# A change to a kernel

A Trainium2 kernel in raw Bass. Each change is traced through the code before it is run; then its result is given, and at the end why.

## The inputs

From the reference program:

~~~python
D_MODEL = 1024
BATCH = 1
SEQ = 128
DEPTH = 2
DEC_BATCH = 1
DEC_SEQ = 256
PAST_LEN = 128
GRID_W = 64
N_MOD = 9
FFN_HIDDEN = 2816
NORM_EPS = 1e-6
GLA_HEADS = 6
GLA_DK = 32
GLA_DV = 64
GLA_QK = GLA_HEADS * GLA_DK
GLA_WIDTH = GLA_HEADS * GLA_DV
GLA_RANK = 16
GLA_TAU = 16.0
GLA_CHUNK = 64
GLA_COLS = 2 * GLA_QK + 2 * GLA_WIDTH + 2 * GLA_RANK
HY_WIDTH = 256
HY_BANDS = 16
HY_EMB = 1 + 2 * HY_BANDS
HY_HIDDEN = 64
HY_CONV_W = 3
HY_TARGET = 1e-2
HY_FAST = 0.3
HY_SLOW = 1.5
HY_COLS = 3 * HY_WIDTH
RW_HEADS = 6
RW_N = 64
RW_WIDTH = RW_HEADS * RW_N
RW_DECAY_RANK = 32
RW_AAA_RANK = 32
RW_GATE_RANK = 64
RW_LN_EPS = 64e-5
RW_COLS = 3 * RW_WIDTH + 2 * RW_DECAY_RANK + RW_AAA_RANK + RW_GATE_RANK
MIX_WIDTH = GLA_WIDTH + HY_WIDTH + RW_WIDTH
IN_COLS = GLA_COLS + HY_COLS + RW_COLS
kernel_name = 'hymba_gla_hyena_rwkv7_flow_backbone_step'
~~~

The reference program's inputs, by name, type and shape:

~~~text
x_prompt: float32 [1, 128, 1024]
x_sample: float32 [1, 256, 1024]
state_gla: float32 [1, 2, 2, 6, 32, 64]
state_rwkv: float32 [1, 2, 2, 6, 64, 64]
c: float32 [1, 1024]
c_ctx: float32 [1024]
ada_w: float32 [2, 1024, 9216]
ada_b: float32 [2, 9216]
ffn1_norm: float32 [2, 1024]
ffn1_w_in: float32 [2, 1024, 5632]
ffn1_w_out: float32 [2, 2816, 1024]
mix_norm: float32 [2, 1024]
mix_w_in: float32 [2, 1024, 3264]
mix_w_out: float32 [2, 1024, 1024]
gla_alpha_w2: float32 [2, 2, 16, 192]
gla_alpha_b: float32 [2, 2, 192]
gla_norm: float32 [2, 64]
hy_conv_w: float32 [2, 3, 768]
hy_conv_b: float32 [2, 768]
hy_w1: float32 [2, 33, 64]
hy_b1: float32 [2, 64]
hy_w2: float32 [2, 64, 64]
hy_b2: float32 [2, 64]
hy_freq: float32 [2, 2, 64]
hy_w3: float32 [2, 64, 512]
hy_bias: float32 [2, 256]
rw_mu: float32 [2, 1312]
rw_w0: float32 [2, 2, 384]
rw_w2: float32 [2, 2, 32, 384]
rw_a0: float32 [2, 384]
rw_a2: float32 [2, 32, 384]
rw_g2: float32 [2, 64, 384]
rw_k_k: float32 [2, 384]
rw_k_a: float32 [2, 384]
rw_r_k: float32 [2, 6, 64]
rw_ln_w: float32 [2, 384]
rw_ln_b: float32 [2, 384]
ffn2_norm: float32 [2, 1024]
ffn2_w_in: float32 [2, 1024, 5632]
ffn2_w_out: float32 [2, 2816, 1024]
final_norm: float32 [1024]
~~~

## The kernel

This version passes the check below. Parts that the changes do not touch are left out, as marked.

~~~python
import math
from contextlib import ExitStack
import numpy as np
import concourse.bass as bass
from concourse import mybir
D_MODEL, DEPTH, N_MOD, FFN = 1024, 2, 9, 2816
CTX, LAT, GRID_W = 128, 256, 64
TOK = CTX + LAT
KT = D_MODEL // 128
C = 64
NCH = TOK // C
PADT = TOK + 4
# ... lines 13 to 32 left out
PAD_AT = (1, CTX + 3)
# ... lines 34 to 55 left out
class Steps:
    def __init__(self, names):
        self.names = names.split()
        self.at = 0
        assert len(set(self.names)) == len(self.names)
    def __getitem__(self, name):
        return self.names.index(name) + 1
    def step(self, name):
        assert self.names[self.at] == name, (self.names[self.at], name)
        self.at += 1
        return 1
def build(nc, x_in, cond, ada_w, ada_b, w1_in, w1_out, mix_in, mix_out, w2_in, w2_out, gains, final_gain, chan, lowrank_a,
# ... lines 68 to 73 left out
    def sb(scope, name, shape, dt=F32):
        names[0] += 1
        return scope.enter_context(nc.sbuf_tensor(f"{name}_{names[0]}", shape, dt))
    with stack:
# ... lines 78 to 92 left out
        PS = stack.enter_context(nc.psum_tensor("ps", [128, 8 * 512], F32))
        SEMS = [stack.enter_context(nc.semaphore(f"s{i}")) for i in range(24)]
        sem_range = range(min(s.num for s in SEMS), max(s.num for s in SEMS) + 1)
        assert len(sem_range) == len(SEMS)
        def cst(name, lo=0, hi=None, p0=0, p1=128):
            a, b = CONST[name]
            return CST[p0:p1, a + lo:(b if hi is None else a + hi)]
        def bank(b, n=512, p0=0, p1=128):
            return PS[p0:p1, b * 512:b * 512 + n]
        def chn(name, k=0, p0=0, p1=128):
            return CHN[p0:p1, CH[name] + k:CH[name] + k + 1]
        def mm(out, lhsT, rhs, start=True, stop=True):
            return nc.tensor.matmul(out, lhsT, rhs, start=start, stop=stop)
# ... lines 106 to 115 left out
        load_done, cond_done = SEMS[:2]
        with ExitStack() as scope, nc.Block() as block:
            CND = sb(scope, "cond", [128, KT, 2])
            @block.sync
            def _(sp):
                sp.dma_start(CND[:, :, :], cond).then_inc(cond_done, 16)
                sp.dma_start(X[:, :, :], x_in).then_inc(load_done, 16)
                sp.dma_start(CST[:, :], const).then_inc(load_done, 16)
                sp.dma_start(ADB[:, :], ada_b).then_inc(load_done, 16)
                sp.wait_ge(load_done, 48)
            @block.scalar
            def _(act):
                act.wait_ge(cond_done, 16)
                nc.scalar.activation(SCN[:, :, :], CND[:, :, :], ACT.Silu)
            @block.vector
            def _(dve):
                nc.vector.memset(EPS[:, 0:1], NORM_EPS)
                nc.vector.memset(EPS[:, 1:2], RW_LN_EPS)
        zero_semaphores()
        class Ada:
# ... lines 136 to 145 left out
            def products(self, pe, n):
                for i in range(self.at, min(self.at + n, self.groups * KT)):
                    g, kt, u = i // KT, i % KT, i // (KT // 2)
                    b = kt % (KT // 2)
                    if b == 0:
                        pe.wait_ge(self.raw_full[u % self.slots], 16 * (u // self.slots + 1))
                    last = mm(bank(self.banks[g], ADA_W, 0, 2), SCN[:, kt, :], self.RAW[:, u % self.slots, b * ADA_W:(b + 1) * ADA_W],
                              kt == 0, kt == KT - 1)
                    if b == KT // 2 - 1:
                        last.then_inc(self.used, 1)
                self.at = min(self.at + n, self.groups * KT)
            def row(self, act, g):
                act.wait_ge(self.used, 2 * g + 2)
                nc.scalar.activation(self.ROW[:, g, :], bank(self.banks[g], ADA_W, 0, 2), ACT.Copy).then_inc(self.row_done, 1)
# ... lines 160 to 172 left out
        def ada_stage(k, groups):
            with ExitStack() as scope, nc.Block() as block:
                ADA = Ada(scope, SEMS[0:9], 6, [g % 7 for g in range(groups)])
                @block.sync
                def _(sp):
                    ADA.load(sp, k * groups)
                @block.tensor
                def _(pe):
                    ADA.products(pe, groups * KT)
                    ADA.turn(pe, 7)
                @block.scalar
                def _(act):
                    for g in range(groups):
                        ADA.row(act, g)
                @block.vector
                def _(dve):
                    ADA.add_bias(dve, 7, k * groups, k * (groups * ADA_T) + 3 * KT)
# ... lines 190 to 200 left out
        def derived_parameters(dve, done):
# ... lines 202 to 204 left out
            nc.vector.tensor_scalar(DRV[:, 22:25], CHN[:, CH["k_a"]:CH["k_a"] + 3], -1.0, 1.0, ALU.mult, ALU.add).then_inc(done, 1)
        class Stream:
# ... lines 207 to 212 left out
            def load(self, sp, j, s, k, src, cols):
                if type(k) is not int or j + s * k >= 2:
                    sp.wait_ge(self.rest_ready, k * s + (j - 1))
                sp.dma_start(self.RAW[:, j % 2, 0:cols], src).then_inc(self.raw_full[j % 2], 16)
# ... lines 217 to 241 left out
        class Norm:
# ... lines 243 to 260 left out
            def heads(self, act):
                for dt in range(KT):
                    act.wait_ge(self.xn_done, 3 + dt)
                    nc.scalar.activation(HHI[:, dt, :], self.SQ[:, dt, :], ACT.Copy).then_inc(self.head_done, 1)
# ... lines 265 to 305 left out
                def _(sp):
                    if which == 0:
                        layer_parameters(sp, lay, par_done)
                    for u in range(g1):
                        W.load(sp, u, 2, 0, rows(w_mixo, lay * N_MIXO + u), 2048)
                    def in_pair(k, last):
                        for j in range(2):
                            W.load(sp, g1 + j, 2, k, rows(w_in, lay * N_IN + k * 2 + j), IN_COLS)
                    def out_quad(k, last):
                        for j in range(4):
                            W.load(sp, g2 + j, 4, k, rows(w_out, lay * N_OUT + k * 4 + j), OUT_COLS)
                    peeled(sp, N_IN // 2, in_pair)
                    peeled(sp, N_OUT // 4, out_quad)
# ... lines 319 to 425 left out
        def mix_in_stage(lay, P, PR):
            pb_done, pad_done = SEMS[11:13]
            with ExitStack() as scope, nc.Block() as block:
# ... lines 429 to 431 left out
                def _(sp):
                    W.load(sp, 0, 2, 0, rows(mix_in, lay * N_MIX), 2048)
                    W.load(sp, 1, 2, 0, rows(mix_in, lay * N_MIX + 1), 2048)
                    with sp.Fori(1, N_MIX // 2) as k:
                        for j in range(2):
                            W.load(sp, j, 2, k, rows(mix_in, lay * N_MIX + k * 2 + j), 2048)
                    W.load(sp, N_MIX - 1, 2, 0, rows(mix_in, lay * N_MIX + (N_MIX - 1)), 2048)
# ... lines 439 to 449 left out
                def _(act):
# ... lines 451 to 454 left out
                    def body(j, k, permuted):
# ... lines 456 to 458 left out
                        for t in range(2):
                            ps = bank(2 * j + t, TOK)
                            tile = k * 4 + (2 * j + t - (N_PLAIN if permuted else 0))
                            row = (PR if permuted else P)[:, ds(tile, 1), :].rearrange("p o t -> p (o t)")
                            nc.scalar.activation(row[:, PAD_AT[0]:PAD_AT[0] + CTX], ps[:, 0:CTX], ACT.Copy)
                            dst, src = row[:, PAD_AT[1]:PAD_AT[1] + LAT], ps[:, CTX:TOK]
                            if permuted:
                                dst = dst.rearrange("p (c r) -> p c r", r=LAT // GRID_W)
                                src = src.rearrange("p (r c) -> p c r", c=GRID_W)
# ... lines 468 to 471 left out
                def _(dve):
                    W.split_rest(dve, 0, 2, 0, 2048)
                    for at in (0, CTX + 1, CTX + 2, PADT - 1):
                        nc.vector.memset(P[:, :, at:at + 1], 0.0)
                        last = nc.vector.memset(PR[:, :, at:at + 1], 0.0)
                    last.then_inc(pad_done, 1)
                    N.normalise(dve)
                    def body(j, k, permuted):
                        if not (type(k) is int and k == N_MIX // 2):
                            W.split_rest(dve, j + 1, 2, k, 2048)
                    units(dve, body)
                @block.tensor
                def _(pe):
                    N.sums(pe)
                    def body(j, k, permuted):
                        pe.wait_ge(W.rest_ready, k * 2 + (j + 1))
                        if not (type(k) is int and k == 0):
                            pe.wait_ge(pb_done, k * 2 + (j - 1))
                        for t in range(2):
                            for kt in range(KT):
                                if type(k) is int and k == 0 and j == 0 and t == 0:
                                    pe.wait_ge(N.rest_done, kt + 1)
                                last = three_pass(bank(2 * j + t, TOK), *W.block(j, t * KT + kt), HHI[:, kt, :], HLO[:, kt, :],
                                                  kt == 0, kt == KT - 1)
                        last.then_inc(W.used, 1)
                    units(pe, body)
            zero_semaphores()
        CHUNKS = [(PAD_AT[0] - 1 if c < 2 else PAD_AT[1] - 1 - CTX) + C * c for c in range(NCH)]
        W386 = PADT - 2
# ... lines 501 to 503 left out
        def hyena_stage(lay, P):
            load_done, pe_done, act_done, dve_done = SEMS[0:4]
# ... lines 506 to 510 left out
            with ExitStack() as scope, nc.Block() as block:
# ... lines 512 to 521 left out
                PR = sb(scope, "products", [128, 4, SB])
# ... lines 523 to 528 left out
                def _(sp):
                    sp.dma_start(HC[:, :], hconst).then_inc(load_done, 16)
                    sp.dma_start(HW[:, :], rows(hy_w, lay)).then_inc(load_done, 16)
                @block.tensor
                def _(pe):
                    pe.wait_ge(load_done, 32)
# ... lines 535 to 575 left out
                def _(act):
# ... lines 577 to 588 left out
                    nc.scalar.activation(HHI[:, 3:5, :], OT[:, :, :], ACT.Copy).then_inc(act_done, AC.step("head"))
                @block.vector
                def _(dve):
                    for i in range(6):
                        row = P[:, T_HY + i, :]
# ... lines 594 to 609 left out
                    for i in (1, 2):
                        u = H[:, i - 1, :]
                        dve.wait_ge(pe_done, PE[f"h{i}"])
                        nc.vector.tensor_scalar(u, bank(i - 1, TOK, 0, HY_HID), chn("hy_b", i - 1, 0, HY_HID),
                                                chn("hy_f", i - 1, 0, HY_HID), ALU.add, ALU.mult).then_inc(dve_done, DV.step(f"a{i}"))
# ... lines 615 to 658 left out
        def shift_mix(dve, row, n, i, s, t, out, done, steps, name):
            nc.vector.tensor_tensor(s, row[:, 0:W386], row[:, 2:2 + W386], ALU.add)
            nc.vector.tensor_scalar(t, row[:, 1:1 + W386], DRV[0:n, ds(i, 1)], None, ALU.mult).then_inc(done, steps.step(name + "_s"))
            dve.wait_ge(done, steps[name + "_s"])
            for (a, b), ss, tt in zip(SEGS, seg2(s), seg2(t)):
                last = nc.vector.scalar_tensor_tensor(out[:, a:b], ss, DRV[0:n, ds(i + 11, 1)], tt, ALU.mult, ALU.add)
            last.then_inc(done, steps.step(name))
        def gla_stage(lay, P, PR, TG, AL):
            load_done, pe_done, act_done, dve_done = SEMS[0:4]
# ... lines 668 to 674 left out
            with ExitStack() as scope, nc.Block() as block:
                K1 = sb(scope, "k_tile1", [64, W386])
                XB = sb(scope, "decay_in", [128, 4, W386])
                EX = sb(scope, "exp", [128, 4, W386])
                CU = sb(scope, "cum", [128, 4, W386])
                EP = sb(scope, "exp_cum", [128, 4, W386])
                EN = sb(scope, "exp_minus_cum", [128, 4, W386])
# ... lines 682 to 691 left out
                SH = sb(scope, "shift_sum", [128, W386])
                SHT = sb(scope, "shift_own", [128, W386])
                QD, KD, O, SQ = XB, EX, EP[:, 0:3, 0:TOK], EN[:, 0:3, 0:TOK]
                OT = CU[:, 0:3, 0:TOK]
                @block.sync
                def _(sp):
                    for z, c in ((0, 2), (1, NCH - 1)):
                        sp.dma_start(SS[:, :, z, c, :], gla_s0[ds(lay, 1), :, z, :, :].rearrange("o p t v -> (o p) t v"))\
                            .then_inc(load_done, 16)
                    sp.wait_ge(dve_done, DV["s1"])
                    sp.dma_start(gla_out0[ds(lay, 1), :, :, :].rearrange("o p z v -> (o p) z v"), FIN[:, 0, :, :]).then_inc(load_done, 16)
                    sp.dma_start(gla_out1[ds(lay, 1), :, :, :].rearrange("o p z v -> (o p) z v"), FIN[0:64, 1, :, :]).then_inc(load_done, 16)
                    sp.wait_ge(load_done, 64)
                @block.tensor
                def _(pe):
# ... lines 707 to 715 left out
                    last.then_inc(pe_done, PE.step("vt"))
# ... lines 717 to 724 left out
                    for z in range(2):
                        for c in range(NCH):
                            e, tt = c % 2, c // 2
# ... lines 728 to 764 left out
                def _(act):
                    nc.scalar.activation(SG[:, :, :], P[:, T_G:T_G + 3, 1:1 + W386], ACT.Silu).then_inc(act_done, AC.step("silu"))
# ... lines 767 to 778 left out
                    act.wait_ge(pe_done, PE["vt"])
                    nc.scalar.activation(VT[:, :, :], PS[:, 4 * 512:7 * 512].rearrange("p (t c) -> p t c", t=3)[:, :, 0:GLA_W], ACT.Copy)\
                        .then_inc(act_done, AC.step("vt"))
# ... lines 782 to 792 left out
                    nc.scalar.activation(SQ, O, ACT.Square).then_inc(act_done, AC.step("sq"))
# ... lines 794 to 797 left out
                    nc.scalar.activation(HHI[:, 0:3, :], OT, ACT.Copy).then_inc(act_done, AC.step("head"))
                @block.vector
                def _(dve):
                    nc.vector.tensor_copy(K1[:, :], P[64:128, T_QK1, 1:1 + W386]).then_inc(dve_done, DV.step("k1"))
# ... lines 802 to 833 left out
                    last.then_inc(dve_done, DV.step("zero"))
                    dve.wait_ge(dve_done, DV["zero"])
                    dve.wait_ge(pe_done, PE["upd"])
                    dve.wait_ge(load_done, 32)
# ... lines 838 to 869 left out
                    shift_mix(dve, XALR[:, :], 32, 10, SH[0:32, :], SHT[0:32, :], AL[:, :], dve_done, DV, "al")
                    dve.wait_ge(act_done, AC["o"])
                    for t in range(2):
                        dve.wait_ge(pe_done, PE[f"inter{t}"])
                        for h in ((0, 1, 2, 3), (4, 5))[t]:
                            p = slice(64 * (h % 2), 64 * (h % 2) + 64)
                            last = nc.vector.tensor_tensor(O[p, h // 2, :], bank(4 + h % 4, TOK, p.start, p.stop), O[p, h // 2, :], ALU.add)
# ... lines 877 to 880 left out
                    nc.vector.tensor_tensor(SN[:, :, :], SN[:, :, :], O, ALU.mult).then_inc(dve_done, DV.step("on"))
                    dve.wait_ge(dve_done, DV["on"])
                    for a, b, at in ((0, CTX, 0), (CTX, TOK, CTX + 2)):
                        last = nc.vector.scalar_tensor_tensor(OT[:, :, a:b], SN[:, :, a:b], chn("gla_norm"), SG[:, :, at:at + b - a],
                                                              ALU.mult, ALU.mult)
                    last.then_inc(dve_done, DV.step("out"))
                    dve.wait_ge(act_done, AC["head"])
# ... lines 888 to 916 stand in the diff
                G2 = sb(scope, "g", [128, TOK])
                SIG = sb(scope, "sig_w", [128, 2, TOK])
                CUM = sb(scope, "cum", [128, 2, TOK])
                E1 = sb(scope, "decay_incl", [128, 2, TOK])
                E2 = sb(scope, "decay_inv", [128, 2, TOK])
                E3 = sb(scope, "decay_excl", [128, 2, TOK])
                AR = sb(scope, "ar", [128, 2, NCH, 2, C])
# ... lines 924 to 944 stand in the diff
                    return [(z, s, ((t, 1 - t), (2 + t, 5 - t))[s][z]) for z in Z2 for s in Z2 if t < 2 or s == 1]
                def pchn(name, k=0):
                    return CHN[:, ds(pr + (CH[name] + k), 1)]
                PROBS = [(c, e) for c in range(NCH) for e in Z2]
                @block.sync
                def _(sp):
                    sp.dma_start(ST[:, 0, 1:4:2, :], rw_s0[ds(lay * NP + pr, 1), :, :, :].rearrange("o p z v -> (o p) z v"))\
                        .then_inc(load_done, 16)
                    ADA.load(sp, ada_first)
                    sp.wait_ge(dve_done, DV["st1"])
                    sp.dma_start(rw_out[ds(lay * NP + pr, 1), :, :, :].rearrange("o p z v -> (o p) z v"), FIN[:, :, :])\
                        .then_inc(load_done, 16)
                    sp.wait_ge(load_done, 32)
                @block.tensor
                def _(pe):
                    pe.wait_ge(act_done, AC["w2"])
# ... lines 961 to 968 left out
                    last.then_inc(pe_done, PE.step("vt"))
                    ADA.products(pe, 3)
                    pe.wait_ge(dve_done, DV["kx2"])
                    mm(bank(4, TOK), cst("heads"), KX2[:, :]).then_inc(pe_done, PE.step("kk"))
                    ADA.products(pe, 3)
                    pe.wait_ge(dve_done, DV["rk"])
                    mm(bank(5, TOK), cst("heads"), RK[:, :]).then_inc(pe_done, PE.step("bonus"))
                    ADA.products(pe, 10)
                    for z in Z2:
                        pe.wait_ge(dve_done, DV[f"ab{z}"])
                        if z == 0:
                            pe.wait_ge(act_done, AC["kstd"])
                            pe.wait_ge(ADA.row_done, 2)
                        else:
                            pe.wait_ge(dve_done, DV["q0"])
                            pe.wait_ge(act_done, AC["bt0"])
                        for c, e in PROBS:
                            a, r = (BK[half(e), z, c, :, :].rearrange("p x t -> p (x t)"), AR[half(e), z, c, :, :].rearrange("p x t -> p (x t)"))
                            mm(PS[:, e * 1024 + c * 128:e * 1024 + c * 128 + 128], a, r)
                            mm(bank(6, TOK, 64 * e, 64 * e + 64)[:, c * C:c * C + C], AR[half(e), z, c, 0, :], BK[half(e), z, c, 0, :])
                            mm(bank(7, TOK, 64 * e, 64 * e + 64)[:, c * C:c * C + C], BK[half(e), z, c, 0, :], AR[half(e), z, c, 0, :])
# ... lines 990 to 1040 stand in the diff
                        pe.wait_ge(ADA.row_done, 4)
                    pe.wait_ge(act_done, AC["vt"])
                    for t in range(4):
                        pe.wait_ge(dve_done, DV[f"st{t - 1}" if t else "s9_1"])
                        if t == 0:
                            pe.wait_ge(load_done, 16)
                        now = chunks(t)
                        for z, s, c in now:
                            m = 2 * z + s
                            for e in Z2:
                                out = PS[half(e), m * 64:m * 64 + 64]
                                mm(out, AR[half(e), z, c, 0, :], ST[half(e), t % 2, m, :], True, False)
                                last = mm(out, MR[:, z, c, e, 0:C], UV[:, z, c, e, :], False, True)
                        last.then_inc(pe_done, PE.step(f"x{t}"))
                        ADA.products(pe, 1)
                        pe.wait_ge(dve_done, DV[f"x{t}"])
                        for z, s, c in now:
                            m = 2 * z + s
                            for e in Z2:
                                last = mm(bank(1 + e, 256, 0, 64)[:, m * 64:m * 64 + 64], Y[half(e), z, c, :], XS[half(e), m, :])
# ... lines 1061 to 1063 left out
                        if t < 3:
                            for z, s, c in now:
                                m = 2 * z + s
                                for e in Z2:
                                    last = mm(PS[half(e), 2560 + m * 64:2560 + m * 64 + 64], BT[:, z, c, e, :], UV[:, z, c, e, :])
                            last.then_inc(pe_done, PE.step(f"s{t}"))
                            ADA.products(pe, 1)
                        for z, s, c in now:
                            m = 2 * z + s
                            for e in Z2:
                                out = bank(3 + z, TOK, 64 * e, 64 * e + 64)[:, c * C:c * C + C]
                                mm(out, UV[:, z, c, e, :], MR[:, z, c, e, C:2 * C], True, False)
                                last = mm(out, ST[half(e), t % 2, m, :], AR[half(e), z, c, 1, :], False, True)
                        last.then_inc(pe_done, PE.step(f"o{t}"))
                        ADA.products(pe, 1)
                    ADA.products(pe, 48)
                    pe.wait_ge(dve_done, DV["o"])
                    mm(bank(0, TOK), cst("heads"), O[:, :]).then_inc(pe_done, PE.step("mu"))
# ... lines 1082 to 1087 stand in the diff
                    act.wait_ge(pe_done, PE["low"])
                    for z in Z2:
                        last = nc.scalar.activation(SIG[:, z, :], bank(z, TOK), ACT.Sigmoid, bias=pchn("w0", 3 * z))
                    last.then_inc(act_done, AC.step("sigw"))
                    nc.scalar.activation(AA[:, :], bank(2, TOK), ACT.Sigmoid, bias=pchn("a0")).then_inc(act_done, AC.step("siga"))
                    act.wait_ge(dve_done, DV["cum"])
                    nc.scalar.activation(E1[:, :, :], CUM[:, :, :], ACT.Exp, scale=-DECAY).then_inc(act_done, AC.step("e1"))
                    nc.scalar.activation(E2[:, :, :], CUM[:, :, :], ACT.Exp, scale=DECAY).then_inc(act_done, AC.step("e2"))
                    act.wait_ge(dve_done, DV["cx"])
                    nc.scalar.activation(E3[:, :, :], CX[:, :, :], ACT.Exp, scale=-DECAY).then_inc(act_done, AC.step("e3"))
                    nc.scalar.activation(G2[:, :], bank(3, TOK), ACT.Copy).then_inc(act_done, AC.step("g"))
                    act.wait_ge(pe_done, PE["vt"])
                    for z in Z2:
                        last = nc.scalar.activation(UV[64:128, z, :, :, :].rearrange("p c e v -> p (c e v)"), PS[64:128, 3072:3072 + 768], ACT.Copy)
                    last.then_inc(act_done, AC.step("vt"))
                    act.wait_ge(pe_done, PE["kk"])
                    act.wait_ge(dve_done, DV["kfloor"])
                    nc.scalar.activation(RS[:, :], RS[:, :], ACT.Sqrt).then_inc(act_done, AC.step("kstd"))
                    ADA.row(act, 0)
                    ADA.row(act, 1)
                    for z in Z2:
                        act.wait_ge(pe_done, PE[f"gram{z}"])
# ... lines 1110 to 1123 stand in the diff
                    act.wait_ge(pe_done, PE["o3"])
                    nc.scalar.activation(RS[:, :], bank(4, TOK), ACT.Copy).then_inc(act_done, AC.step("ob"))
                    if groups > 2:
                        ADA.row(act, groups - 1)
                    act.wait_ge(dve_done, DV["oc"])
                    nc.scalar.activation(RK[:, :], OC[:, :], ACT.Square).then_inc(act_done, AC.step("sq"))
                    act.wait_ge(pe_done, PE["var"])
                    nc.scalar.activation(RS[:, :], bank(1, TOK), ACT.Sqrt, scale=1.0 / RW_N, bias=cst_lneps).then_inc(act_done, AC.step("std"))
                    act.wait_ge(dve_done, DV["out"])
                    nc.scalar.activation(HHI[:, ds(pr + 5, 1), :].rearrange("p o t -> p (o t)"), OTU[:, :], ACT.Copy)\
                        .then_inc(act_done, AC.step("head"))
                @block.vector
                def _(dve):
                    def wait_own(name):
                        dve.wait_ge(dve_done, DV[name])
                    def tt(out, a, b, op, name):
                        return nc.vector.tensor_tensor(out, a, b, op).then_inc(dve_done, DV.step(name))
                    nc.vector.tensor_copy(A2[:, :], LRA[0:32, ds(pr * 128 + GLA_QK, 128)]).then_inc(dve_done, DV.step("a2"))
                    for i, name in enumerate("rkv"):
# ... lines 1143 to 1149 stand in the diff
                    tt(KX2[:, :], KX[:, :], KX[:, :], ALU.mult, "kx2")
                    dve.wait_ge(pe_done, PE["kk"])
                    nc.vector.tensor_scalar(RS[:, :], bank(4, TOK), 1e-24, None, ALU.max).then_inc(dve_done, DV.step("kfloor"))
                    dve.wait_ge(act_done, AC["siga"])
                    nc.vector.tensor_scalar(KM[:, :], AA[:, :], pchn("k_a"), DRV[:, ds(pr + 22, 1)], ALU.mult, ALU.add)\
                        .then_inc(dve_done, DV.step("kt"))
                    wait_own("kt")
                    tt(KM[:, :], k, KM[:, :], ALU.mult, "km")
                    wait_own("km")
                    nc.vector.scalar_tensor_tensor(RK[:, :], r, pchn("r_k"), KM[:, :], ALU.mult, ALU.mult).then_inc(dve_done, DV.step("rk"))
                    dve.wait_ge(act_done, AC["sigw"])
                    nc.vector.tensor_tensor_scan(CUM[:, 0, :], cst("scan", 0, TOK), SIG[:, 0, :], 0.0, ALU.mult, ALU.add)
                    nc.vector.tensor_tensor_scan(CUM[:, 1, ::-1], cst("scan", TOK, 2 * TOK)[:, ::-1], SIG[:, 1, ::-1], 0.0, ALU.mult, ALU.add)\
                        .then_inc(dve_done, DV.step("cum"))
                    wait_own("cum")
                    tt(CX[:, :, :], CUM[:, :, :], SIG[:, :, :], ALU.subtract, "cx")
                    dve.wait_ge(pe_done, PE["bonus"])
                    tt(BON[:, :], bank(5, TOK), v, ALU.mult, "bon")
                    dve.wait_ge(act_done, AC["kstd"])
                    nc.vector.reciprocal(RS[:, :], RS[:, :]).then_inc(dve_done, DV.step("kinv"))
                    wait_own("kinv")
                    tt(KK[:, :], KX[:, :], RS[:, :], ALU.mult, "kk")
                    wait_own("kk")
                    nc.vector.scalar_tensor_tensor(BN[:, :], KK[:, :], -1.0, AA[:, :], ALU.mult, ALU.mult).then_inc(dve_done, DV.step("bn"))
                    wait_own("bn")
                    dve.wait_ge(act_done, AC["e3"])
                    def ch(ap):
                        return ap.rearrange("p (c t) -> p c t", t=C)
                    for z in Z2:
                        nc.vector.tensor_tensor(AR[:, z, :, 0, :], ch(KK[:, :]), ch(E3[:, z, :]), ALU.mult)
                        nc.vector.tensor_tensor(AR[:, z, :, 1, :], ch(r), ch(E1[:, z, :]), ALU.mult)
                        nc.vector.tensor_tensor(BK[:, z, :, 0, :], ch(BN[:, :]), ch(E2[:, z, :]), ALU.mult)
# ... lines 1182 to 1209 stand in the diff
                            tt(Y[:, z, :, :], XQ[:, z, :, 1, :], ch(bank(4 * z + 2, TOK)), ALU.add, f"s{i}_{z}")
                    for t in range(4):
                        now = chunks(t)
                        ms = slice(0, 4) if t < 2 else slice(1, 4, 2)
                        dve.wait_ge(pe_done, PE[f"x{t}"])
                        nc.vector.tensor_copy(XS[:, ms, :], bank(0, 256).rearrange("p (m v) -> p m v", v=64)[:, ms, :])\
                            .then_inc(dve_done, DV.step(f"x{t}"))
                        dve.wait_ge(pe_done, PE[f"u{t}"])
                        for z, s, c in now:
                            a = (2 * z + s) * 64
                            last = nc.vector.tensor_copy(UV[0:64, z, c, :, :], PS[0:64, 512:1536].rearrange("p (e x) -> p e x", e=2)[:, :, a:a + 64])
# ... lines 1221 to 1224 left out
                        if t == 0:
                            dve.wait_ge(load_done, 16)
                        tt(TMP[:, ms, :], bank(5, 256).rearrange("p (m v) -> p m v", v=64)[:, ms, :], ST[:, t % 2, ms, :], ALU.add, f"t{t}")
# ... lines 1228 to 1239 left out
                    nc.vector.scalar_tensor_tensor(OC[:, :], bank(0, TOK), -1.0 / RW_N, O[:, :], ALU.mult, ALU.add).then_inc(dve_done, DV.step("oc"))
# ... lines 1241 to 1245 left out
                    nc.vector.tensor_scalar(OC[:, :], OC[:, :], pchn("ln_w"), pchn("ln_b"), ALU.mult, ALU.add).then_inc(dve_done, DV.step("ln"))
# ... lines 1247 to 1261 left out
        def layer(lay, groups):
            ffn_stage(lay, 0, w1_in, w1_out, None)
            with ExitStack() as mixer:
                TG = sb(mixer, "tanh_w_sig_g", [128, TOK])
                AL = sb(mixer, "a_low", [32, TOK])
                PR = sb(mixer, "p_rwkv", [128, N_TILES - N_PLAIN, PADT])
                with ExitStack() as plain:
                    P = sb(plain, "p", [128, N_PLAIN, PADT])
# ... lines 1270 to 1279 left out
        with ExitStack() as scope, nc.Block() as block:
            SQ = sb(scope, "square", [128, KT, TOK])
# ... lines 1282 to 1285 left out
            def _(sp):
                sp.dma_start(FG[:, :], final_gain).then_inc(gain_done, 16)
                sp.wait_ge(y_done, 2 + KT)
                sp.dma_start(y_out, SQ[:, :, :]).then_inc(out_done, 16)
                sp.wait_ge(out_done, 16)
            @block.scalar
            def _(act):
                for dt in range(KT):
                    nc.scalar.activation(SQ[:, dt, :], X[:, dt, :], ACT.Square).then_inc(sq_done, 1)
                act.wait_ge(sum_done, 1)
                nc.scalar.activation(STD[:, :], bank(7, TOK), ACT.Sqrt, scale=1.0 / D_MODEL, bias=cst_eps).then_inc(std_done, 1)
            @block.tensor
            def _(pe):
                for dt in range(KT):
                    pe.wait_ge(sq_done, dt + 1)
                    last = mm(bank(7, TOK), cst("ones"), SQ[:, dt, :], dt == 0, dt == KT - 1)
                last.then_inc(sum_done, 1)
            @block.vector
            def _(dve):
                dve.wait_ge(std_done, 1)
                nc.vector.reciprocal(RSTD[:, :], STD[:, :]).then_inc(y_done, 1)
                dve.wait_ge(y_done, 1)
                nc.vector.tensor_tensor(SQ[:, :, :], X[:, :, :], RSTD[:, :].unsqueeze(1).to_broadcast([128, KT, TOK]), ALU.mult)\
                    .then_inc(y_done, 1)
                dve.wait_ge(y_done, 2)
                dve.wait_ge(gain_done, 16)
                for dt in range(KT):
                    nc.vector.tensor_scalar(SQ[:, dt, :], SQ[:, dt, :], FG[:, dt:dt + 1], None, ALU.mult).then_inc(y_done, 1)
# ... lines 1314 to 1323 left out
    before = (t[:, None] < t[None, :], t[:, None] > t[None, :])
# ... lines 1325 to 1467 left out
~~~

## The check

Each version is built for the chip and then run in the instruction-level simulator with its race detector on. The run must end, and the outputs must be finite and agree with the reference within bounds. A version can fail by a data race, a semaphore race, a deadlock, NaN or inf, wrong values, a read of memory that it has not written, or a refusal by the build. The simulator fills memory that was never written with NaN and refuses most reads of bytes that still belong to an earlier tile.

## Change 1, to the kernel above

~~~diff
--- before.py
+++ after.py
@@ -888,29 +888,27 @@
                     nc.vector.tensor_tensor(HLO[:, 0:3, :], OT, HHI[:, 0:3, :].bitcast(F32), ALU.subtract).then_inc(dve_done, DV.step("rest"))
             zero_semaphores()
         def rwkv_stage(lay, pr, PR, TG, AL, groups):
-            load_done, pe_done, act_done, dve_done = SEMS[0:4]
+            load_done, pe_done, act_done, dve_done, pool_done = SEMS[0:5]
             Z2 = range(2)
             inv = [f"s{i}_{z}" for i in range(1, 10) for z in Z2]
             PE = Steps("low vt kk bonus gram0 gram1 " + " ".join(inv) + " " +
                        " ".join(f"x{t} u{t} s{t} o{t}" for t in range(3)) + " x3 u3 o3 mu var")
-            AC = Steps("w2 sigw siga e1 e2 e3 g vt kstd bt0 bt1 " + " ".join(f"s{i}_{z}" for i in (1, 2, 3, 5, 6) for z in Z2) +
+            AC = Steps("w2 sigw siga e1 e2 e3 g vt kstd bt0 bd0 bt1 bd1 " + " ".join(f"s{i}_{z}" for i in (1, 2, 3, 5, 6) for z in Z2) +
                        " ob sq std head")
             DV = Steps("a2 r_s r k_s k v_s v kx kx2 kfloor kt km rk cum cx bon kinv kk bn ab0 ab1 st_init "
-                       "mr0 d0 q0 mr1 d1 q1 " + " ".join(f"s{i}_{z}" for i in (1, 2, 3, 4, 7, 8, 9) for z in Z2) + " " +
+                       "d0 mr0 q0 d1 mr1 q1 " + " ".join(f"s{i}_{z}" for i in ("1", "2t", "2", "3") for z in Z2) +
+                       " s4b_0 s4_0 s4b_1 s4_1 " + " ".join(f"s{i}_{z}" for i in (6, 7, 8, 9) for z in Z2) + " " +
                        " ".join(f"x{t} u{t} t{t} st{t}" for t in range(3)) + " x3 u3 o oc rinv on ln bo out rest")
+            PL = Steps("zero et0 et1")
             DECAY = math.exp(-0.5)
             with ExitStack() as scope, nc.Block() as block:
                 W2 = sb(scope, "w2_g2", [128, 128])
                 A2 = sb(scope, "a2", [32, 128])
                 RKV = sb(scope, "rkv", [128, 3, TOK])
-                SH = sb(scope, "shift_sum", [128, W386])
-                SHT = sb(scope, "shift_own", [128, W386])
                 KX = sb(scope, "k_scaled", [128, TOK])
                 KX2 = sb(scope, "square", [128, TOK])
                 RS = sb(scope, "std", [128, TOK])
-                KK = sb(scope, "kk", [128, TOK])
                 AA = sb(scope, "a", [128, TOK])
-                BN = sb(scope, "b", [128, TOK])
                 KM = sb(scope, "k_mod", [128, TOK])
                 RK = sb(scope, "rk", [128, TOK])
                 BON = sb(scope, "bonus", [128, TOK])
@@ -924,21 +922,24 @@
                 BK = sb(scope, "bk", [128, 2, NCH, 2, C])
                 MR = sb(scope, "gram", [128, 2, NCH, 2, 2 * C])
                 BT = sb(scope, "bk_tok", [128, 2, NCH, 2, RW_N])
-                D = sb(scope, "d", [128, 2, NCH, C])
                 XQ = sb(scope, "power_and_q", [128, 2, NCH, 2, C])
-                ET = sb(scope, "e_t", [128, 2, NCH, C])
-                D2 = sb(scope, "d2", [128, 2, NCH, C])
-                D4 = sb(scope, "d4", [128, 2, NCH, C])
-                Y = sb(scope, "inverse_t", [128, 2, NCH, C])
+                BD = [sb(scope, f"diag_{i}", [128, 2, NCH, 128]) for i in range(5)]
                 UV = sb(scope, "uv", [128, 2, NCH, 2, RW_N])
                 ST = sb(scope, "state_t", [128, 2, 4, RW_N])
                 XS = sb(scope, "x_sum", [128, 4, RW_N])
                 TMP = sb(scope, "state_sum", [128, 4, RW_N])
                 FIN = sb(scope, "final_state", [128, 2, RW_N])
-                D8, GS, EX = D, D4, D2
-                ADA = Ada(scope, SEMS[4:11], 4 if groups <= 2 else 3, [6, 7, 0, 5, 6, 7][:groups])
+                CX, O, OC, OTU = SIG, KX, KX2, RK
+                KK, BN = KX, AA
+                def by_chunk(buf):
+                    return buf[:, :, :].rearrange("p z (c t) -> p z c t", t=C)
+                D, D2, D4, Y = by_chunk(CX), by_chunk(E2), by_chunk(E3), by_chunk(CUM)
+                ET, GS = by_chunk(RKV), D4
+                BT1, BD1, BD2, BT2, BET = BD
+                BD4, BT4, BD8, BQ, BEX = BT1, BD1, BD2, BT1, BD1
+                SH, SHT = (E[:, :, :].rearrange("p z t -> p (z t)")[:, 0:W386] for E in (E3, E2))
+                ADA = Ada(scope, SEMS[5:10], 2, [6, 7, 0, 5, 6, 7][:groups])
                 ada_first = lay * N_ADA + (ADA_FIRST + pr * groups)
-                CX, O, OC, OTU = SIG, KX, KX2, RK
                 def half(e):
                     return slice(64 * e, 64 * e + 64)
                 def chunks(t):
@@ -990,51 +991,56 @@
                             last = mm(bank(4 + e)[:, c * C:c * C + C], a, cst("istack", 0, 64, 64 * e, 64 * e + 64))
                         last.then_inc(pe_done, PE.step(f"gram{z}"))
                     def each(z, b, lhsT, rhs):
-                        for c, e in PROBS:
-                            last = mm(PS[half(e), b * 512 + c * C:b * 512 + c * C + C], lhsT(c, half(e)), rhs(c, half(e)))
+                        for c in range(NCH):
+                            last = mm(PS[:, b * 512 + c * C:b * 512 + c * C + C], lhsT[:, z, c, :], rhs(c))
                         return last
                     def q_of(z):
-                        return lambda c, h: XQ[h, z, c, 1, :]
+                        return lambda c: XQ[:, z, c, 1, :]
                     def t_of(z):
-                        return lambda c, h: XQ[h, z, c, 0, :]
+                        return lambda c: XQ[:, z, c, 0, :]
                     def of(buf, z):
-                        return lambda c, h: buf[h, z, c, :]
+                        return lambda c: buf[:, z, c, :]
                     for z in Z2:
-                        pe.wait_ge(dve_done, DV["q1"])
-                        pe.wait_ge(act_done, AC["bt1"])
-                        each(z, 4 * z + 2, t_of(z), of(D, z))
-                        each(z, 4 * z + 3, of(D, z), t_of(z)).then_inc(pe_done, PE.step(f"s1_{z}"))
+                        pe.wait_ge(act_done, AC[f"bd{z}"])
+                        pe.wait_ge(dve_done, DV["mr1"])
+                        if z:
+                            pe.wait_ge(dve_done, DV["q1"])
+                        else:
+                            pe.wait_ge(act_done, AC["bt1"])
+                        each(z, 4 * z + 2, BT1, of(D, z))
+                        each(z, 4 * z + 3, BD1, t_of(z)).then_inc(pe_done, PE.step(f"s1_{z}"))
                     for z in Z2:
                         pe.wait_ge(dve_done, DV[f"s1_{z}"])
                         pe.wait_ge(act_done, AC[f"s1_{z}"])
-                        each(z, 4 * z, of(D2, z), t_of(z))
-                        each(z, 4 * z + 1, of(D2, z), q_of(z))
-                        each(z, 4 * z + 2, t_of(z), of(D2, z)).then_inc(pe_done, PE.step(f"s2_{z}"))
+                        for c in range(NCH):
+                            mm(PS[:, 2048 * z + c * 128:2048 * z + c * 128 + 128], BD2[:, z, c, :], XQ[:, z, c, :, :].rearrange("p x t -> p (x t)"))
+                        each(z, 4 * z + 2, BT2, of(D2, z)).then_inc(pe_done, PE.step(f"s2_{z}"))
                     for z in Z2:
                         pe.wait_ge(dve_done, DV[f"s2_{z}"])
                         pe.wait_ge(act_done, AC[f"s2_{z}"])
-                        each(z, 4 * z + 3, of(D4, z), q_of(z))
-                        each(z, 4 * z + 2, t_of(z), of(D4, z)).then_inc(pe_done, PE.step(f"s3_{z}"))
+                        each(z, 4 * z + 3, BD4, q_of(z))
+                        each(z, 4 * z + 2, BT4, of(D4, z)).then_inc(pe_done, PE.step(f"s3_{z}"))
                     for z in Z2:
                         pe.wait_ge(dve_done, DV[f"s3_{z}"])
                         pe.wait_ge(act_done, AC[f"s3_{z}"])
-                        each(z, 4 * z + 3, of(D8, z), q_of(z)).then_inc(pe_done, PE.step(f"s4_{z}"))
+                        each(z, 4 * z + 3, BD8, q_of(z)).then_inc(pe_done, PE.step(f"s4_{z}"))
                         ADA.products(pe, 1)
                     for z in Z2:
-                        pe.wait_ge(dve_done, DV[f"s4_{z}"])
-                        each(z, 4 * z + 2, q_of(z), lambda c, h: cst("istack", 0, 64, h.start, h.stop)).then_inc(pe_done, PE.step(f"s5_{z}"))
+                        pe.wait_ge(dve_done, DV[f"s4b_{z}"])
+                        each(z, 4 * z + 2, BQ, lambda c: cst("istack")).then_inc(pe_done, PE.step(f"s5_{z}"))
                         ADA.products(pe, 1)
                     for z in Z2:
                         pe.wait_ge(act_done, AC[f"s5_{z}"])
-                        each(z, 4 * z + 3, of(ET, z), of(GS, z)).then_inc(pe_done, PE.step(f"s6_{z}"))
+                        pe.wait_ge(dve_done, DV[f"s4_{z}"])
+                        pe.wait_ge(pool_done, PL[f"et{z}"])
+                        each(z, 4 * z + 3, BET, of(GS, z)).then_inc(pe_done, PE.step(f"s6_{z}"))
                         ADA.products(pe, 1)
                     for i in (7, 8, 9):
                         for z in Z2:
                             if i == 7:
                                 pe.wait_ge(act_done, AC[f"s6_{z}"])
-                            else:
-                                pe.wait_ge(dve_done, DV[f"s{i - 1}_{z}"])
-                            each(z, 4 * z + 2, of(EX, z), q_of(z) if i == 7 else of(Y, z)).then_inc(pe_done, PE.step(f"s{i}_{z}"))
+                            pe.wait_ge(dve_done, DV[f"s{i - 1}_{z}"])
+                            each(z, 4 * z + 2, BEX, q_of(z) if i == 7 else of(Y, z)).then_inc(pe_done, PE.step(f"s{i}_{z}"))
                             ADA.products(pe, 1)
                     if groups > 2:
                         ADA.products(pe, 4)
@@ -1082,6 +1088,17 @@
                     ADA.turn(pe, 2)
                     pe.wait_ge(act_done, AC["sq"])
                     mm(bank(1, TOK), cst("heads"), RK[:, :]).then_inc(pe_done, PE.step("var"))
+                @block.gpsimd
+                def _(pool):
+                    for buf in BD:
+                        last = nc.gpsimd.memset(buf[:, :, :, :].rearrange("p z c t -> p (z c t)"), 0.0)
+                    last.then_inc(pool_done, PL.step("zero"))
+                    pool.wait_ge(pool_done, PL["zero"])
+                    for z in Z2:
+                        pool.wait_ge(dve_done, DV[f"q{z}"])
+                        for e in Z2:
+                            last = nc.gpsimd.tensor_copy(BET[half(e), z, :, 64 * e:64 * e + 64], ET[half(e), z, :, :])
+                        last.then_inc(pool_done, PL.step(f"et{z}"))
                 @block.scalar
                 def _(act):
                     nc.scalar.activation(W2[:, :], LRW[:, ds(pr * 128, 128)], ACT.Copy).then_inc(act_done, AC.step("w2"))
@@ -1110,14 +1127,21 @@
                         for e in Z2:
                             last = nc.scalar.activation(BT[:, z, :, e, :], bank(4 + e, TOK).rearrange("p (c v) -> p c v", v=RW_N), ACT.Copy)
                         last.then_inc(act_done, AC.step(f"bt{z}"))
-                    def copy(dst, b):
-                        return nc.scalar.activation(dst, bank(b, TOK).rearrange("p (c t) -> p c t", t=C), ACT.Copy)
-                    for i, buf, b in ((1, D2, 2), (2, D4, 2), (3, D8, 2), (5, GS, 2), (6, EX, 3)):
+                        act.wait_ge(pool_done, PL["zero"])
+                        act.wait_ge(dve_done, DV[f"d{z}"])
+                        for buf, src in ((BD1, D[:, z, :, :]), (BT1, XQ[:, z, :, 0, :])):
+                            for e in Z2:
+                                last = nc.scalar.activation(buf[half(e), z, :, 64 * e:64 * e + 64], src[half(e)], ACT.Copy)
+                        last.then_inc(act_done, AC.step(f"bd{z}"))
+                    for i, diag, plain, b in ((1, BD2, D2, 2), (2, BD4, D4, 2), (3, BD8, None, 2), (5, None, GS, 2), (6, BEX, None, 3)):
                         for z in Z2:
                             act.wait_ge(pe_done, PE[f"s{i}_{z}"])
-                            last = copy(buf[:, z, :, :], 4 * z + b)
-                            if i == 2:
-                                last = copy(XQ[:, z, :, 0, :], 4 * z)
+                            src = bank(4 * z + b, TOK).rearrange("p (c t) -> p c t", t=C)
+                            if diag is not None:
+                                for e in range(1 if i == 6 else 2):
+                                    last = nc.scalar.activation(diag[half(e), z, :, 64 * e:64 * e + 64], src[half(e)], ACT.Copy)
+                            if plain is not None:
+                                last = nc.scalar.activation(plain[:, z, :, :], src, ACT.Copy)
                             last.then_inc(act_done, AC.step(f"s{i}_{z}"))
                     for g in range(2, groups - 1):
                         ADA.row(act, g)
@@ -1143,7 +1167,7 @@
                         if i:
                             wait_own("rkv"[i - 1])
                         row = PR[:, ds(pr + (T_R - N_PLAIN + 3 * i), 1), :].rearrange("p o t -> p (o t)")
-                        shift_mix(dve, row, 128, pr + 3 * i, SH[:, :], SHT[:, :], RKV[:, i, :], dve_done, DV, name)
+                        shift_mix(dve, row, 128, pr + 3 * i, SH, SHT, RKV[:, i, :], dve_done, DV, name)
                     r, k, v = RKV[:, 0, :], RKV[:, 1, :], RKV[:, 2, :]
                     nc.vector.tensor_scalar(KX[:, :], k, pchn("k_k"), None, ALU.mult).then_inc(dve_done, DV.step("kx"))
                     wait_own("kx")
@@ -1182,28 +1206,44 @@
                         tt(BK[:, z, :, 1, :], ch(KM[:, :]), ch(E2[:, z, :]), ALU.mult, f"ab{z}")
                     nc.vector.memset(UV[0:64, :, :, :, :].rearrange("p z c e v -> p (z c e v)"), 0.0)
                     nc.vector.memset(ST[:, 0, 0:4:2, :], 0.0).then_inc(dve_done, DV.step("st_init"))
+                    def mask(name, w):
+                        return cst(name, w * C, w * C + C).unsqueeze(1).to_broadcast([128, NCH, C])
                     for z in Z2:
                         dve.wait_ge(pe_done, PE[f"gram{z}"])
+                        nc.vector.tensor_tensor(D[:, z, :, :], ch(bank(6, TOK)), mask("diag", z), ALU.mult)
+                        tt(XQ[:, z, :, 0, :], ch(bank(7, TOK)), mask("diag", 1 - z), ALU.mult, f"d{z}")
                         for e in Z2:
                             last = nc.vector.tensor_tensor(MR[:, z, :, e, :], PS[:, e * 1024:e * 1024 + 768].rearrange("p (n x) -> p n x", x=128),
                                                            cst("causal", z * 128, z * 128 + 128).unsqueeze(1).to_broadcast([128, NCH, 128]),
                                                            ALU.mult)
                         last.then_inc(dve_done, DV.step(f"mr{z}"))
-                        def mask(name, w):
-                            return cst(name, w * C, w * C + C).unsqueeze(1).to_broadcast([128, NCH, C])
-                        nc.vector.tensor_tensor(D[:, z, :, :], ch(bank(6, TOK)), mask("diag", z), ALU.mult)
-                        nc.vector.tensor_tensor(ET[:, z, :, :], ch(bank(7, TOK)), mask("off", 1 - z), ALU.mult)
-                        tt(XQ[:, z, :, 0, :], ch(bank(7, TOK)), mask("diag", 1 - z), ALU.mult, f"d{z}")
                         wait_own(f"d{z}")
-                        tt(XQ[:, z, :, 1, :], XQ[:, z, :, 0, :], cst("istack").unsqueeze(1).to_broadcast([128, NCH, C]), ALU.add, f"q{z}")
+                        nc.vector.tensor_tensor(XQ[:, z, :, 1, :], XQ[:, z, :, 0, :], cst("istack").unsqueeze(1).to_broadcast([128, NCH, C]), ALU.add)
+                        tt(ET[:, z, :, :], ch(bank(7, TOK)), mask("off", 1 - z), ALU.mult, f"q{z}")
                     for z in Z2:
                         dve.wait_ge(pe_done, PE[f"s1_{z}"])
-                        nc.vector.tensor_copy(XQ[:, z, :, 0, :], ch(bank(4 * z + 3, TOK))).then_inc(dve_done, DV.step(f"s1_{z}"))
+                        src = ch(bank(4 * z + 3, TOK))
+                        for e in Z2:
+                            nc.vector.tensor_copy(BT2[half(e), z, :, 64 * e:64 * e + 64], src[half(e)])
+                        nc.vector.tensor_copy(XQ[:, z, :, 0, :], src).then_inc(dve_done, DV.step(f"s1_{z}"))
+                    t4 = [PS[:, 2048 * z:2048 * z + 768].rearrange("p (c x t) -> p c x t", x=2, t=C) for z in Z2]
+                    for z in Z2:
+                        dve.wait_ge(pe_done, PE[f"s2_{z}"])
+                        for e in Z2:
+                            last = nc.vector.tensor_copy(BT4[half(e), z, :, 64 * e:64 * e + 64], t4[z][half(e), :, 0, :])
+                        last.then_inc(dve_done, DV.step(f"s2t_{z}"))
                     for i in (2, 3, 4):
                         for z in Z2:
                             dve.wait_ge(pe_done, PE[f"s{i}_{z}"])
-                            new = ch(bank(4 * z + (1 if i == 2 else 3), TOK))
+                            new = t4[z][:, :, 1, :] if i == 2 else ch(bank(4 * z + 3, TOK))
+                            if i == 4:
+                                for e in Z2:
+                                    last = nc.vector.tensor_tensor(BQ[half(e), z, :, 64 * e:64 * e + 64], XQ[half(e), z, :, 1, :], new[half(e)], ALU.add)
+                                last.then_inc(dve_done, DV.step(f"s4b_{z}"))
                             tt(XQ[:, z, :, 1, :], XQ[:, z, :, 1, :], new, ALU.add, f"s{i}_{z}")
+                    for z in Z2:
+                        dve.wait_ge(pe_done, PE[f"s6_{z}"])
+                        nc.vector.tensor_copy(BEX[64:128, z, :, 64:128], ch(bank(4 * z + 3, TOK))[64:128]).then_inc(dve_done, DV.step(f"s6_{z}"))
                     for i in (7, 8, 9):
                         for z in Z2:
                             dve.wait_ge(pe_done, PE[f"s{i}_{z}"])
~~~

### Trace

1. Hunks in order.
 - Names: `pool_done` becomes SEMS[4]. AC gains `bd0 bd1`. DV is reordered and gains `s2t`, `s4b` and `s6`. PL is "zero et0 et1". SH, SHT, KK and BN lose their own storage.
 - Buffers: D, ET, D2, D4 and Y lose storage. Five BD tensors [128,2,6,128] arrive, with aliases onto SIG, E2, E3, CUM, RKV, KX and AA. Ada goes to 2 slots on SEMS[5:10].
 - PE: each chunk is one 128-row product against a block-diagonal lhsT. s2 merges two products over banks 4z and 4z+1.
 - Pool: memsets of BD, then copies of ET into BET.
 - ACT: `bd{z}` copies and diagonal copies for s1, s2, s3 and s6.
 - DVE: SH/SHT arguments, gram order d, mr, q, and new steps s2t, s4b, s6.

2. Do the step lists match issue order? DVE issues d0, mr0, q0, d1, mr1, q1, then s1_0, s1_1, s2t_0, s2t_1, s2_0, s2_1, s3_0, s3_1, s4b_0, s4_0, s4b_1, s4_1, s6_0, s6_1, then 7 to 9. The DV string expands to exactly that. ACT issues bt0, bd0, bt1, bd1, then s1, s2, s3, s5, s6 per z, which is the AC string. Pool issues zero, et0, et1. No assertion in `step` fires.

3. Does Ada have enough semaphores? `Ada(scope, SEMS[0:9], 6, ...)` has three beyond its slots. Here five are given for 2 slots, again three beyond. The constructor is left out, but the count agrees. `16 * (u // self.slots + 1)` follows the slot count. SP issues the ST load before `ADA.load`, so `load_done` 16 does not depend on Ada. SP then throttles on products, and products wait only on loads. No cycle appears.

4. Space: BD adds 5*2*6*128*4 = 30720 bytes per partition. Removed are 2*386*4 = 3088, 2*1536 = 3072 and 5*3072 = 15360, together 21520, plus one or two Ada slots of 16*ADA_W bytes each. ADA_W is left out; if it were 512 the change would be +1008 or -7184. The total cannot be formed.

5. Early aliases. SH/SHT are the first 386 of 768 elements of E3/E2. ACT writes E2 after `DV["cum"]` and E3 after `DV["cx"]`, both later than step `v`, which follows the last read. Between rows the `wait_own("rkv"[i - 1])` guards reuse. `tt(KK[:, :], KX[:, :], RS[:, :]...)` is now in place at equal addresses; PE's kk product reads KX2, not KX. BN over AA is in place too, and AA's other reader, `kt`, comes earlier on DVE and is closed by `wait_own("kt")`.

6. Late aliases. D over SIG/CX: ACT's E3 Exp reads CX, and DVE passed `AC["e3"]` before D is written. ET[z] over r and k: their last printed reads are the AR product for r, and KX/KM for k, all earlier on DVE. v is RKV[:,2] and stays intact. D2 over E2 and D4 over E3 are written by ACT after PE s1 and s2, which follow both `ab` steps. Y over CUM is written from s7, long after E1 and E2. E1, the buffer inclusive decay sits in, is not aliased. Does a left-out line read an overwritten one? The DVE tail lines left out cannot be decided here.

7. gram phase. gram0 writes banks 0-7. DVE reads 6, 7, then 0-3, then 7; ACT reads 4, 5. gram1 waits q0 and bt0; q0 follows mr0, so all banks are free. s1_0 writes banks 2 and 3 after mr1, their last reader, while DVE may still read bank 7 for q1: different banks. s1_1 writes 6 and 7 after `DV["q1"]`. Is XQ[0,1] ready for s2_0? q0 precedes mr1, which PE has passed. The unincremented XQ add precedes the incremented ET op on the strict FIFO VectorE, and q covers it.

8. Who zeroes the off-diagonal blocks? Pool memsets all five and increments `zero`; it waits on that before copying into BET. ACT waits `zero` before BT1/BD1. ACT's BD2 and DVE's BT2 come after `PE["s1_z"]`; PE waited `bd{z}`, and ACT waited `zero`. The chain closes without a DVE wait on Pool. PE's BET read waits `PL[f"et{z}"]`. Pool operands are SBUF only and keep their partitions.

9. Reuse of BD storage, z = 0:
 - BD4 = BT1 and BT4 = BD1 are written after PE s2_0, and their old contents were read in s1_0. The Trainium skill says MATMULs complete in program order, so s2_0 covers s1_0.
 - BD8 = BD2: read in s2, overwritten after s3.
 - BQ = BT1: BD4 read in s3, written by DVE after s4.
 - BEX = BD1: BT4 read in s3, written after s6.
 Every write touches only the diagonal blocks, so zeros survive. z = 1 has its own slices.

10. s2 layout: c=0 takes columns 0-127, c=3 takes 384-511, c=4 takes 512-639, c=5 ends at 768. No product crosses a bank. `t4` splits x=0 (T4) and x=1 (the Q term). T4 is wanted only as lhsT in s3, supplied by BT4, so dropping the plain XQ copy is harmless. PE s3_0 waits `DV["s2_0"]`, later than s2t_0. ACT reads 4z+2 meanwhile, a different bank.

11. Algebra: a block-diagonal lhsT gives D_e^T rhs_e in each half. BQ = q + new equals the updated q that s5 formerly read. `cst("istack")` has the same 64 columns on all partitions. DVE's s4b reads XQ from s3_z, ordered through PE s4_z's wait on it; s4 then overwrites XQ in queue order after s4b.

12. s5 may start after s4b while DVE still reads bank 4z+3 for s4. s5 writes 4z+2, whose last reader ACT s3 was awaited. s6 writes 4z+3 after `DV["s4_z"]`. Clean.

13. s6: ACT and DVE both read bank 4z+3 at once. Collision? ACT's loop is `range(1 if i == 6 else 2)`, so partitions 0-63; DVE takes `[64:128]`. The Trainium skill's PSUM page measures different quadrants of one bank as clean. s7 waits both AC s6 and DV s6, so both blocks are present. DVE blocking on s6 cannot stall it: s6 needs ACT s5, DV s4 and Pool et, all already reachable.

14. Ada bank 0 products begin after s4_0. Its t4 readers are s2t_0 and s2_0, before `DV["s3_0"]`, which PE passed. Bank 5 (group 3) comes later, after s2_1. Group 2 and 3 products total 12 + 4 = 16, as `row_done` 4 needs.

15. Every traced chain closes. The riskiest new access is the simultaneous ACT/DVE read of bank 4z+3, closed by the quadrant split of `range(1 if i == 6 else 2)` against `[64:128]`. What remains is the unsummed space and the left-out lines. The forecast is a pass.

Verdict before the run: it passes the check (chance of passing: 84 in 100).

### Result

The version failed with a data race.

~~~text
RaceCondition: Single-core race (core 0)
WRITE(power_and_q_90) without proper synchronization with prior op READ(power_and_q_90) which is DVE instruction #396, but this WRITE is only synchronized with DVE instructions through #394.
Prior Instruction I-4178 : DVE TensorTensor wait:S[s1]>=13 out=[dt.float32@diag_0_91_set:[[1536, 64], [128, 6], [1, 64]]] in=[dt.float32@power_and_q_90_set+64:[[1536, 64], [128, 6], [1, 64]], dt.float32@ps_set+1536:[[4096, 64], [1, 384]]] op=AluOpType.add 
Current Instruction I-4180 : DVE TensorTensor out=[dt.float32@power_and_q_90_set+64:[[1536, 128], [128, 6], [1, 64]]] in=[dt.float32@power_and_q_90_set+64:[[1536, 128], [128, 6], [1, 64]], dt.float32@ps_set+1536:[[4096, 128], [1, 384]]] op=AluOpType.add  update:S[s3]++1
~~~

## Why change 1 failed

Another version passed the same check. Against the failing version:

~~~diff
--- before.py
+++ after.py
@@ -897,7 +897,7 @@
                        " ob sq std head")
             DV = Steps("a2 r_s r k_s k v_s v kx kx2 kfloor kt km rk cum cx bon kinv kk bn ab0 ab1 st_init "
                        "d0 mr0 q0 d1 mr1 q1 " + " ".join(f"s{i}_{z}" for i in ("1", "2t", "2", "3") for z in Z2) +
-                       " s4b_0 s4_0 s4b_1 s4_1 " + " ".join(f"s{i}_{z}" for i in (6, 7, 8, 9) for z in Z2) + " " +
+                       " s4b_0 s4b_1 s4_0 s4_1 " + " ".join(f"s{i}_{z}" for i in (6, 7, 8, 9) for z in Z2) + " " +
                        " ".join(f"x{t} u{t} t{t} st{t}" for t in range(3)) + " x3 u3 o oc rinv on ln bo out rest")
             PL = Steps("zero et0 et1")
             DECAY = math.exp(-0.5)
@@ -1240,7 +1240,11 @@
                                 for e in Z2:
                                     last = nc.vector.tensor_tensor(BQ[half(e), z, :, 64 * e:64 * e + 64], XQ[half(e), z, :, 1, :], new[half(e)], ALU.add)
                                 last.then_inc(dve_done, DV.step(f"s4b_{z}"))
+                                continue
                             tt(XQ[:, z, :, 1, :], XQ[:, z, :, 1, :], new, ALU.add, f"s{i}_{z}")
+                    for z in Z2:
+                        wait_own(f"s4b_{z}")
+                        tt(XQ[:, z, :, 1, :], XQ[:, z, :, 1, :], ch(bank(4 * z + 3, TOK)), ALU.add, f"s4_{z}")
                     for z in Z2:
                         dve.wait_ge(pe_done, PE[f"s6_{z}"])
                         nc.vector.tensor_copy(BEX[64:128, z, :, 64:128], ch(bank(4 * z + 3, TOK))[64:128]).then_inc(dve_done, DV.step(f"s6_{z}"))
~~~

The race is between two VectorE instructions. `wait:S[s1]>=13` is PE step `s4_0`, so I-4178 is the e = 0 copy `nc.vector.tensor_tensor(BQ[half(e), ...], XQ[half(e), z, :, 1, :], ...)` for z = 0, likely followed by its e = 1 partner. I-4180 is `tt(XQ[:, z, :, 1, :], XQ[:, z, :, 1, :], new, ...)`, which overwrites the q columns just read.

No wait lies between them. The only order comes through PE: `s4_0` waited on `DV["s3_0"]`. Issue order is s3_0, s3_1, then the copy. With the copy as #396, s3_0 is #394, exactly the bound reported. The deciding rule behind the message: a read and a later overwrite of the same bytes by two VectorE instructions need a wait or an explicit drain.

The repair's `continue` and `wait_own(f"s4b_{z}")` before the overwrite supply that order; the reordered DV string keeps `step` consistent. This is a real ordering, not silence. The z = 1 pair had the same gap (not run).

On a chip, the VectorE page's held model (a model, no vendor document) settles it: the e = 1 copy reads SBUF from partition 64 and I-4180 from 0, so I-4180 starts only after every earlier Vector instruction finishes. Only the checker objects.

The trace in hindsight. Step 11 reached the very pair and closed it with "s4 then overwrites XQ in queue order after s4b". Queue order was taken as completion order. The printed code shows the difference: `last.then_inc(dve_done, DV.step(f"s4b_{z}"))` is followed at once by the `tt` with no `wait_own`, while other dependent DVE steps, such as `kinv` to `kk` and `d{z}` to the XQ add, have one. The passing kernel had a single in-place `tt` at this stage, with no separate reader.

Step 6 used the same argument for ET over r, "all earlier on DVE". The verdict holds, but the closing line is `wait_own(f"d{z}")`: d0 comes after `ab1` in the count and so covers the z = 1 read of r. Step 7 also leaned on FIFO for the unincremented XQ add, but there the reader waits on a later increment of the same queue, and the passing version keeps those lines; that step stands. The byte sums in step 4 and the product count in step 14 recount correctly, and step 13's quadrant argument stands. Step 15's "Every traced chain closes" was false.

To carry over. When a change adds a separate reader of a buffer just before an in-place update on the same engine, look for a wait on that reader's increment or on a later one of the same engine's compute, or an explicit drain; this checker does not accept queue order between an earlier read and a later overwrite by two VectorE instructions.
